# A change to a kernel

A Trainium2 kernel in Tile for eight cores. Each change is traced through the code before it is run; then its result is given, and at the end why.

## The inputs

From the reference program:

~~~python
D_MODEL = 1024
BATCH = 1
SEQ = 1024
DEPTH = 1
PLE_DIM = 256
D_FF = 2816
HG_HEADS = 8
HG_DK = 128
HG_DV = 128
HG_WIDTH = HG_HEADS * HG_DK
HG_VWIDTH = HG_HEADS * HG_DV
CHUNK = 64
POOL_WINDOWS = (2, 4, 8, 16)
POOL_GROUPS = 4
POOL_CH = 128
POOL_WIDTH = POOL_GROUPS * POOL_CH
IN_SIZES = (HG_WIDTH, HG_WIDTH, HG_VWIDTH, HG_VWIDTH, POOL_WIDTH, D_MODEL, D_MODEL)
IN_COLS = HG_WIDTH * 2 + HG_VWIDTH * 2 + POOL_WIDTH + 2 * D_MODEL
EPS = 1e-6
kernel_name = "hybrid_hgrn2_pool_macaron_block"
_drawn_inputs = setup_float32
def setup_float32(seed: int = 0) -> dict:
    key = jax.random.key(0)
    ks = jax.random.split(key, 26)
    L = DEPTH
    return {
        "x": jax.random.normal(ks[0], (BATCH, SEQ, D_MODEL), jnp.float32),
        "p": jax.random.normal(ks[1], (DEPTH, BATCH, SEQ, PLE_DIM), jnp.float32),
        "ffn1_norm": _gain(ks[2], (L, D_MODEL)),
        "ffn1_w1": _normal(ks[3], (L, D_MODEL, D_FF), D_MODEL),
        "ffn1_w3": _normal(ks[4], (L, D_MODEL, D_FF), D_MODEL),
        "ffn1_w2": _normal(ks[5], (L, D_FF, D_MODEL), D_FF),
        "mix_norm": _gain(ks[6], (L, D_MODEL)),
        "w_in": _normal(ks[7], (L, D_MODEL, IN_COLS), D_MODEL),
        "hgrn_lb": 0.1 * jax.random.normal(ks[8], (L + 1, HG_WIDTH), jnp.float32),
        "hgrn_onorm": _gain(ks[9], (L, HG_VWIDTH)),
        "w_branch_a": _normal(ks[10], (L, HG_VWIDTH, D_MODEL), HG_VWIDTH),
        "pool_w": _normal(ks[11], (L, POOL_GROUPS, POOL_CH, POOL_CH), POOL_CH),
        "pool_scale": _gain(ks[12], (L, POOL_WIDTH)),
        "w_branch_b": _normal(ks[13], (L, POOL_WIDTH, D_MODEL), POOL_WIDTH),
        "w_out": _normal(ks[14], (L, D_MODEL, D_MODEL), D_MODEL),
        "ffn2_norm": _gain(ks[15], (L, D_MODEL)),
        "ffn2_w1": _normal(ks[16], (L, D_MODEL, D_FF), D_MODEL),
        "ffn2_w3": _normal(ks[17], (L, D_MODEL, D_FF), D_MODEL),
        "ffn2_w2": _normal(ks[18], (L, D_FF, D_MODEL), D_FF),
        "ple_norm": _gain(ks[19], (L, D_MODEL)),
        "ple_w_gate": _normal(ks[20], (L, D_MODEL, D_MODEL), D_MODEL),
        "ple_w_proj": _normal(ks[21], (L, PLE_DIM, D_MODEL), PLE_DIM),
        "ple_post_norm": _gain(ks[22], (L, D_MODEL)),
        "final_norm": _gain(ks[23], (D_MODEL,)),
    }
def setup_float32(seed=0):
    import zlib
    import numpy as np
    out = dict(_drawn_inputs(seed))
    spreads = {}
    factors = {'ffn1_norm': 6.679,
     'mix_norm': 4.826,
     'hgrn_lb': 8.0,
     'hgrn_onorm': 99.517,
     'pool_scale': 79.926,
     'ffn2_norm': 27.494,
     'ple_norm': 200.0,
     'ple_post_norm': 200.0,
     'final_norm': 24.628}
    for name, (base, spread) in spreads.items():
        noise = np.random.default_rng([zlib.crc32(name.encode()), seed]).standard_normal(out[name].shape)
        drawn = base * np.exp(spread * noise) if base else spread * noise
        out[name] = __import__('jax').numpy.asarray(drawn.astype(out[name].dtype))
    for name, factor in factors.items():
        out[name] = (out[name] * factor).astype(out[name].dtype)
    return out
def setup_inputs():
    return {k: jnp.asarray(v).astype(jnp.bfloat16) for k, v in setup_float32(0).items()}
~~~

## The kernel

This version passes the check below. Parts that the changes do not touch are left out, as marked.

~~~python
import numpy as np
import ml_dtypes
import concourse.bass as bass
from concourse import mybir
from concourse.libnrt import PhysicalAddress
from concourse.replica_groups import get_dma_mask_from_physical, logical_to_physical_core_id
from concourse.kernels.custom_comms.operand import DstId, remote_transfer
BF = mybir.dt.bfloat16
F32 = mybir.dt.float32
ACT = mybir.ActivationFunctionType
OP = mybir.AluOpType
P = 128
EPS = 1e-6
GROUP = [list(range(8))]
NFF = 11
WINDOWS = (2, 4, 8, 16)
def input_shard_spec():
    ab = ("core_a", "core_b")
    return {
        "x": (None, ab, None),
        "p": (None, None, ("core_a", "core_b", "hbm"), None),
        "ffn1_w1": (None, None, "hbm"),
# ... lines 23 to 35 left out
NM = 8
def _shared_consts():
    s = np.arange(P)[:, None]
    t = np.arange(P)[None, :]
    parts = [np.eye(P), s <= t]
    for b in (64, 32, 16):
        ref = (t // (2 * b)) * 2 * b + b - 1
        parts.append(np.where(t > ref, (s > ref) & (s <= t), (s > t) & (s <= ref)))
    ref = (t // 16) * 16 + 7
    parts.append(1.0 * ((s > ref) & (s <= t)) - 1.0 * ((s > t) & (s <= ref)))
    parts.append(s > t)
    parts.append((s // 16 == t // 16) & (s <= t))
    return np.concatenate([np.asarray(a, np.float32) for a in parts], axis=1).astype(ml_dtypes.bfloat16)
NRANK = 6 * P + 3
# ... lines 50 to 66 left out
def kernel(tc, ins, outs):
    nc = tc.nc
    pe, act, dve, pool_e, sp = nc.tensor, nc.scalar, nc.vector, nc.gpsimd, nc.sync
    out = outs[0]
    cst_d = nc.inline_tensor(_shared_consts(), name="cst_tab")
    rk_d = nc.inline_tensor(_rank_consts(), name="rank_tab")
    ENG = mybir.EngineType
# ... lines 74 to 79 left out
    ):
        def K(name, shape, dt=BF, tag=None):
            return kp.tile(shape, dt, name=name, tag=tag or name)
        def lg(name, shape, dt=F32):
            return pb.tile(list(shape), dt, name=name, tag="lg")
        def sm(name, shape, dt=F32):
            return ps.tile(list(shape), dt, name=name, tag="sm")
        DEPTH = 3
        CLAMP = float(np.exp(80.0))
        def mm(o, l, r, start, stop):
            pe.matmul(o, lhsT=l, rhs=r, start=start, stop=stop)
# ... lines 91 to 93 left out
        xn = K("xn0", [P, 2, 1024], tag="xn")
        pool_e.dma_start(out=vec[:], in_=ins["ffn1_norm"][0].rearrange("(k c) -> k c", c=P))
        for c in range(2):
            for h in range(2):
# ... lines 98 to 105 left out
        SW = 4 * P + 4 + 32
# ... lines 107 to 110 left out
        def ld(out, in_):
            after, gate_on[0] = gate_on[0], None
            d = sp.dma_start(out=out, in_=in_)
            dep = lambda x: tc.add_manual_dep(d.ins, x.ins.name, mybir.DependencyInfo(
                mybir.DependencyClass.Sync, mybir.DependencyReason.DATA))
            if len(inflight) >= 6:
                dep(inflight[-(DEPTH if len(inflight) > 9 else 6)])
            if after is not None:
                dep(after)
            inflight.append(d)
        def bcast_row(dst, src):
            ld(dst, src.partition_broadcast(P).rearrange("q o c -> q (o c)"))
        lbr = K("lbr", [P, 2, 512], tag="qs")
        def small_loads():
            sp.dma_start(out=vec2[0:8, :], in_=ins["mix_norm"][0].rearrange("(k c) -> k c", c=P))
            sp.dma_start(out=vec2[8:16, :], in_=ins["ffn2_norm"][0].rearrange("(k c) -> k c", c=P))
            sp.dma_start(out=vec2[16:18, :], in_=ins["pool_scale"][0].rearrange("(k c) -> k c", c=P))
# ... lines 128 to 141 left out
        def load_down(n):
            a2 = ins["ffn%d_w2" % n][0]
            w2 = []
            for c in range(6):
                nk = 2 if c < 5 else 1
                t = K("w2_%d_%d" % (n, c), [P, nk, 1024], tag="w2_%d" % c)
                ld(t[:], a2[c * 256:c * 256 + nk * P, :].rearrange("(k p) c -> p k c", p=P))
                w2.append(t)
            return w2
# ... lines 151 to 159 left out
        def load_win(n, tags):
            w = 256 if n == "u" else 512
            cw = w // len(tags)
            ts = []
            for i, tag in enumerate(tags):
                t = K("win_%s%d" % (n, i), [P, 8, cw], tag=tag)
                step = 4 if cw == 512 else 8
                for kk in range(0, 8, step):
                    ld(t[:, kk:kk + step, :], wi[kk * P:(kk + step) * P, bass.ds(hb * w + (off[n] + i * cw), cw)].rearrange("(k p) c -> p k c", p=P))
                ts.append(t)
            return ts
        pool_e.memset(cst[:, 0, :], 0.0)
        pool_e.affine_select(out=cst[:, 0, :], in_=cst[:, 0, :], pattern=[[-1, P]], compare_op=OP.not_equal,
                             fill=1.0, base=0, channel_multiplier=1)
        onB = K("onB", [P, 512])
        win = {"f": load_win("f", ["win_f"])}
        ident = cst[:, 0, :]
        CP, CLEV, CD, CS, MSK = 1, slice(1, 5), 5, 6, 7
# ... lines 178 to 188 left out
        S = K("S", [P, 8, P])
# ... lines 190 to 194 left out
        dve.memset(S[:, 4:8], 0.0)
        onec, mhalf = st[:, 13:14], st[:, 14:15]
        act.activation(st[:, 12:13], onec, ACT.Copy)
        def vbc(r0, n, w):
            return vecT[:, r0:r0 + n].unsqueeze(2).to_broadcast([P, n, w])
        def hs_(h):
            return slice(h * P, (h + 1) * P)
# ... lines 202 to 206 left out
        with cc_cm as cc:
            sem_i = [0]
            def next_sem():
                sem_i[0] += 1
                return cc.sems[sem_i[0] - 1]
            def swap(*pairs):
                sems = [next_sem() for _ in pairs]
                for arm in tc.SwitchCoreId([ENG.Pool], n=128):
                    pa = PhysicalAddress.from_phys(arm.pa.phys ^ 1)
                    for sem, (dst, src) in zip(sems, pairs):
                        cc.remote_dma_fused([remote_transfer(
                            dst_ids=[DstId(rid=pa.rid, pnc=pa.pnc)], dma_engine_mask=0xFFFF,
                            remote_sem=sem.sem, src=src, dst=dst)])
                for sem, (dst, src) in zip(sems, pairs):
                    cc.wait_inc(sem, 16, acquire=[dst])
            def gather(dsts, srcs):
                sems = [[next_sem() for _ in range(2)] for _ in srcs]
                for arm in tc.SwitchCoreId([ENG.Pool], n=256):
                    rank, parity = arm.logical % 8, arm.pa.node_id % 2
                    base = arm.logical % 128 - rank
                    phys = [logical_to_physical_core_id(base + r, parity) for r in range(8)]
                    assert phys[rank] % 128 == arm.pa.phys % 128
                    masks = [get_dma_mask_from_physical(phys[r] % 128, phys[0] % 128) for r in range(8)]
                    for (near, far), dst, src in zip(sems, dsts, srcs):
                        if rank:
                            pa = PhysicalAddress.from_phys(phys[0])
                            cc.remote_dma_fused([remote_transfer(
                                dst_ids=[DstId(rid=pa.rid, pnc=pa.pnc)], dma_engine_mask=masks[rank],
                                remote_sem=(near if rank < 4 else far).sem, src=src, dst=dst[:, rank - 1, :])])
                        else:
                            cc.wait_inc(near, sum(m.bit_count() for m in masks[1:4]), acquire=[dst[:, 0:3, :]])
                            cc.wait_inc(far, sum(m.bit_count() for m in masks[4:]), acquire=[dst[:, 3:7, :]])
            def rpow(dst, mean):
                dve.tensor_scalar(dst, mean, EPS, None, OP.add)
                n = dst.shape[-1]
                pool_e.tensor_tensor(dst, dst, mhalf if n == 1 else mhalf.to_broadcast([P, n]), OP.pow)
            dgs = {}
            def r_diag(i, h):
                dg = wk.tile([P, 2, P], BF, name="dg", tag="dg")
                dve.tensor_scalar(dg[:, 0], ident, rcol[:, i, h:h + 1], None, OP.mult)
                dve.scalar_tensor_tensor(dg[:, 1], ident, rcol[:, i, h:h + 1], dg[:, 0], OP.mult, OP.subtract)
                dgs[h] = dg
            def r_bcast(h, rs):
                for n in range(2):
                    mm(rs[:, hs_(h)], onesf[:], dgs[h][:, n], n == 0, n == 1)
            def r_store(rs):
                act.activation(rbc[:, 0, :], rs[:, 0:256], ACT.Copy)
                act.activation(rbc[:, 1, :], rs[:, 0:256], ACT.Copy, scale=0.5)
# ... lines 255 to 258 left out
            def sq_x(h, c):
                sq = wk.tile([P, 512], BF, name="sqx", tag="sq3")
                act.activation(sq[:], xn[:, h, c * 512:(c + 1) * 512], ACT.Square, scale=1.0 / 32,
                               accum_out=st[:, h * 2 + c:h * 2 + c + 1])
# ... lines 263 to 287 left out
            def up_mm(w1, w3, m, pp, hs, which=(0, 1), ks=range(8), first=True, last=7):
                c = min(m // 2, 4)
                o = (m - 2 * c) * P
                for i in which:
                    w = (w1, w3)[i]
                    for k in ks:
                        mm(pp[:, i, hs], w[c][:, k, o:o + P], hT[:, k, hs], first and k == 0, k == last)
            pend = []
            def up_flush():
                while pend:
                    m, ab, sl, gT = pend.pop(0)
                    dve.tensor_tensor(gT[:, m, :], ab[:, 1, :], sl[:], OP.mult)
            def up_evac(m, pp, gT):
                ab = wk.tile([P, 2, 256], F32, name="ab", tag="ab")
                dve.tensor_tensor(ab[:], pp[:], rbc[:], OP.mult)
                sl = wk.tile([P, 256], F32, name="sl", tag="sl")
                act.activation(sl[:], ab[:, 0, :], ACT.Silu)
                up_flush()
                pend.append((m, ab, sl, gT))
            def new_pp():
                return sm("up", [P, 2, 256])
            ALL = slice(0, 256)
# ... lines 310 to 337 left out
            def send(acc, h, ch, snd, scale):
                cs = slice(ch * 4, ch * 4 + 4)
                sent[0] = act.activation(snd[:, h, cs, :], acc[:], ACT.Copy, scale=scale)
                if ch == 1:
                    swap(*[(r_x1[h * 2 + c][:], snd[:, h, c * 4:c * 4 + 4, :]) for c in range(2)])
            def keep(acc, h, ch, resid, xres, scale):
                cs = slice(ch * 4, ch * 4 + 4)
                if scale == 1.0:
                    dve.tensor_tensor(xres[:, h, cs, :], acc[:], resid[:, h, cs, :], OP.add)
                else:
                    dve.scalar_tensor_tensor(xres[:, h, cs, :], acc[:], scale, resid[:, h, cs, :], OP.mult, OP.add)
            sqs = {}
            sent = [None]
            def take(h, ch, xres, g0, add=True, n_act=0, square=True):
# ... lines 352 to 359 left out
                sq = wk.tile([P, 4, P], BF, name="nsq", tag="nsq")
# ... lines 361 to 363 left out
            def ss_mm(h, rs):
                for ch in range(2):
                    for d in range(4):
                        mm(rs[:, 256 + h:257 + h], sqs[h, ch][:, d, :], oneb[:], ch == 0 and d == 0, ch == 1 and d == 3)
            snd = K("snd1", [P, 2, 8, P], tag="xn")
            def down(h):
                def part(acc, ch, ms):
                    for d in range(4):
                        ds = slice((ch * 4 + d) * P, (ch * 4 + d + 1) * P)
                        for m in ms:
                            mm(acc[:, d, :], w2[m // 2][:, m % 2, ds], gT[:, m, hs_(h)], m == 0 and d == 0, m == NFF - 1 and d == 3)
# ... lines 375 to 410 left out
            def nat(w, h, n):
                t = sm("nat", [P, n])
                for k in range(8):
                    mm(t[:], hT[:, k, hs_(h)], w[:, k, :], k == 0, k == 7)
                return t
            rs = lg("rs", (P, 512))
            def r_col(i, h, rs):
                rpow(rcol[:, i, h:h + 1], rs[:, 256 + h:257 + h])
# ... lines 419 to 469 left out
            ES = K("ES", [P, 2, 512])
            kn = K("kn", [P, 2, 512])
            ke = K("ke", [P, 2, 512])
            E = K("E", [P, 8, 4, P], tag="win_f")
            Ep = K("Ep", [P, 2, 8, P], tag="w2_0")
            tot = K("tot", [P, 8], F32)
            UA = K("UA", [P, 4, P], F32, tag="UA")
            stt = K("stt", [P, SW])
            def sums():
                act.activation(kn[:], lf[:], ACT.Exp)
                dve.tensor_scalar(kn[:], kn[:], -1.0, 1.0, OP.mult, OP.add)
                for h in range(2):
                    sp_ = sm("sfx", [P, 512])
                    mm(sp_[:], cst[:, CS, :], lf[:, h], True, True)
                    act.activation(ES[:, h], sp_[:], ACT.Exp)
                    dve.tensor_tensor(ke[:, h], kn[:, h], ES[:, h], OP.mult)
                totp = sm("totp", [P, 8])
                for n in range(8):
                    mm(totp[:, n:n + 1], lf[:, n // 4, (n % 4) * P:(n % 4 + 1) * P], cst[:, CP, P - 1:P], True, True)
                act.activation(tot[:], totp[:], ACT.Exp)
# ... lines 490 to 493 left out
            def r05(n):
                return rbc[:, 1:2, :].to_broadcast([P, n, 256])
# ... lines 496 to 500 left out
            def dmat(h, e):
                dp = sm("dp", [P, 4, P])
                mm(dp[:], lf[:, h, e * P:(e + 1) * P], cst[:, CLEV, :], True, True)
                act.activation(E[:, h * 4 + e], dp[:], ACT.Exp)
            def ddiag(h):
                dp = sm("dp", [P, 4, P])
                for e in range(4):
                    mm(dp[:, e, :], lf[:, h, e * P:(e + 1) * P], cst[:, CD, :], True, True)
                for i, sgn in enumerate((1.0, -1.0)):
                    act.activation(Ep[:, i, h * 4:h * 4 + 4, :], dp[:], ACT.Exp, scale=sgn)
# ... lines 511 to 562 left out
            def og_mm(h, cols=range(2)):
                if h not in ogps:
                    ogps[h] = sm("ogp", [P, 512])
                for c in cols:
                    for k in range(8):
                        mm(ogps[h][:, c * 256:(c + 1) * 256], hT[:, k, hs_(h)], win["og"][c][:, k, :], k == 0, k == 7)
            def og_act(h):
                act.activation(tog[:, h], ogps[h][:], ACT.Tanh, scale=rh[:, h:h + 1])
                act.activation(sog[:, h], ogps[h][:], ACT.Copy, scale=rh[:, h:h + 1])
            def og_pool(h):
                pool_e.tensor_tensor(sog[:, h], sog[:, h], onB[:], OP.mult)
            def og_dve(h):
                dve.scalar_tensor_tensor(sog[:, h], tog[:, h], 1.0, sog[:, h], OP.add, OP.mult)
            hb_pool, hb_dve = [e_.partition_id() % 2 for e_ in (pool_e, dve)]
            pst_p, pst_d, pst_t = [
                r_st[:].rearrange("p (j h) c -> p h j c", h=2)[:, bass.ds(b_, 1)].rearrange("p o j c -> p (o j) c")
# ... lines 579 to 587 left out
            def state_coefs():
                pool_e.tensor_tensor(tmp[:], pst_p[:, 0:3, 512:516], actB[:, 0], OP.mult)
                pool_e.tensor_tensor(tmp[:], tmp[:], actB[:, 1], OP.add)
                pool_e.tensor_tensor(cf[:, 1, :], actB[:, 0, 1, :], tmp[:, 2, :], OP.mult)
                pool_e.tensor_tensor(cf[:, 0, :], actB[:, 0, 0, :], tmp[:, 2, :], OP.mult)
                pool_e.tensor_tensor(cf[:, 0, :], cf[:, 0, :], tmp[:, 1, :], OP.mult)
                pool_e.tensor_tensor(*bcl(1, pst_p))
            dmat(1, 1)
            og_mm(0, range(1))
# ... lines 597 to 604 left out
            KQ = [KQ01[:, 0], KQ01[:, 1], K("KQ2", [P, 8, P], tag="w2_5")[:]]
# ... lines 606 to 624 left out
            def gate_mul(t):
                for c in range(2):
                    dve.tensor_tensor(xga[:, c].rearrange("p (a b) -> p a b", a=2), t[c][:], r05(2), OP.mult)
            def gate_tanh(dst):
                for c in range(2):
                    act.activation(dst[:, c * 2:c * 2 + 2, :].rearrange("p a b -> p (a b)"), xga[:, c], ACT.Tanh)
# ... lines 631 to 665 left out
            for h in range(2):
                o_ps = lg("o_ps", (P, 4, P))
                ops.append(o_ps)
                for e in range(4):
# ... lines 670 to 672 left out
                    mm(o_ps[:, e, :], qt[:, h * 4 + e, :], (S0b if h == 0 else Sm)[:, e, :], False, True)
            pool_e.tensor_tensor(hl[:], pst_p[:, 0:3, 516:548], prev[:].unsqueeze(2).to_broadcast([P, 3, 32]), OP.mult)
            for jj in (1, 2):
                pool_e.tensor_tensor(hl[:, 0], hl[:, 0], hl[:, jj], OP.add)
            pool_e.tensor_tensor(pl[:, :, 0:16], pl[:, :, 0:16], hl[:, 0].rearrange("p (g t) -> p g t", g=2), OP.add)
            og_pool(1)
            for h in range(2):
                og_dve(h)
            def head_norm(h):
                for e in range(4):
                    sq = wk.tile([P, P], BF, name="osq", tag="osq")
                    act.activation(sq[:], ops[h][:, e, :], ACT.Square, scale=128.0 ** -0.5, accum_out=so[:, h, e:e + 1])
                rpow(so[:, h], so[:, h])
            otps = {}
            def head_out(h):
                for e in range(4):
                    dve.scalar_tensor_tensor(og[:, h, e, :], ops[h][:, e, :], so[:, h, e:e + 1], sog[:, h, e * P:(e + 1) * P], OP.mult, OP.mult)
            def head_send(h):
                otp = sm("otp", [P, 4, P], BF)
                for e in range(4):
                    pe.transpose(otp[:, e, :], og[:, h, e, :], ident)
                dve.tensor_copy(osnd[:, h], otp[:])
                swap((r_o[:, h], osnd[:, h]))
            def mix():
                mp = sm("mix", [P, 2, 256])
                for g in range(2):
                    mm(mp[:, g, :], pw[:, g, :], pl[:, g, :], True, True)
                for g in range(2):
                    sent[0] = act.activation(osm[:, g, :], mp[:, g, :], ACT.Copy, scale=vecT[:, 24 + g:25 + g])
                swap((r_m[:], osm[:]))
# ... lines 703 to 726 left out
            gate_mul(gbp)
            gate_tanh(sgb)
            t2 = K("t2", [P, 4, 256], F32, tag="w2_3")
            yb = [sm("yb", [P, 2, 256]) for _ in range(2)]
            for c in range(4):
                cs = hs_(c)
                for k in range(4):
                    mm(yb[c // 2][:, c % 2, :], wb[:, k, cs], osm[:, k, :] if k < 2 else r_m[:, k - 2, :], k == 0, k == 3)
            for c in range(4):
                dve.scalar_tensor_tensor(t2[:, c, :], sgb[:, c, :], 1.0, yb[c // 2][:, c % 2, :], OP.add, OP.mult)
            ya = [lg("ya", (P, 4, P)) for _ in range(2)]
            def ya_mm(h, src, k0, cs=range(4)):
                for c in cs:
                    for k in range(4):
                        mm(ya[h][:, c, :], wa[:, k0 + k, hs_(c)], src[:, h, k, :], (k0, c, k) == (0, 0, 0), (k0, c, k) == (4, 3, 3))
            def y_out(h):
                t1 = wk.tile([P, 4, P], F32, name="ty1", tag="ab")
                dve.scalar_tensor_tensor(t1[:], sga[:, :, hs_(h)], 1.0, ya[h][:], OP.add, OP.mult)
                dve.tensor_tensor(yT[:, :, hs_(h)], t1[:], t2[:, :, hs_(h)], OP.add)
            ya_mm(0, osnd, 0)
            ya_mm(1, osnd, 0, range(2))
            ya_mm(0, r_o, 4)
            y_out(0)
            ya_mm(1, osnd, 0, range(2, 4))
            ya_mm(1, r_o, 4)
            y_out(1)
            ep = []
            def ep_mm(n, ks):
                if n == len(ep):
                    ep.append(sm("ep", [P, 512]))
                for k in ks:
                    mm(ep[n][:], pT[:, k, :], wp[:, k, n * 512:(n + 1) * 512], k == 0, k == 1)
            def wout(h):
                accs = [sm("acc", [P, 4, P]) for _ in range(2)]
                def part(ch, ks):
                    for k in ks:
                        for d in range(4):
                            mm(accs[ch][:, d, :], wo[:, k, (ch * 4 + d) * P:(ch * 4 + d + 1) * P], yT[:, k, hs_(h)], k == 0 and d == 0, k == 3 and d == 3)
                for ch in range(2):
                    part(ch, range(4))
                    send(accs[ch], h, ch, snd2, 0.5)
                    if h == 0:
                        keep(accs[ch], 0, ch, x1, x2, 0.5)
                    else:
                        take(0, ch, x2, 16, n_act=1, square=False)
                        if ch == 1:
                            for c in range(2):
                                keep(accs[c], 1, c, x1, x2, 0.5)
            wout(0)
            wout(1)
            gate_on[0] = sent[0]
            for t, l in zip((w1n, w3n), load_up(2, (2, 3, 4))):
                t.extend(l)
            w2n = load_down(2)
            bcast_row(gpost[:], ins["ple_post_norm"][0:1, :])
            bcast_row(gple[:], ins["ple_norm"][0:1, :])
            bcast_row(gfin[:], ins["final_norm"].rearrange("(o c) -> o c", o=1))
            for ch in range(2):
                act.activation(sqs[0, ch][:], x2[:, 0, ch * 4:ch * 4 + 4, :], ACT.Square)
            ev = K("ev", [P, 1024], tag="kT")
            for n in range(2):
                ep_mm(n, range(2))
            ex = K("ex", [P, 1024], F32, tag="win_v")
            for n in range(2):
                act.activation(ex[:, n * 512:(n + 1) * 512], ep[n][:], ACT.Copy)
            x2b = K("x2b", [P, 2, 8, P], tag="xT")
            gT = K("gT2", [P, NFF, 256], tag="gT")
            NS = 4
            pps = [lg("up", (P, 2, 256)) if m == 2 else new_pp() for m in range(NS)]
            rs = lg("rs", (P, 512))
            for ch in range(2):
                take(1, ch, x2, 16, n_act=1)
            for h in range(2):
                for ks in (range(4), (5, 6, 7, 4)):
                    for m in range(3):
                        up_mm(w1n, w3n, m, pps[m], hs_(h), (0,), ks, last=4)
                for m in range(NS):
                    up_mm(w1n, w3n, m, pps[m], hs_(h), (1,) if m < 3 else (0, 1))
                    if m == 1:
                        ss_mm(h, rs)
                        r_col(2, h, rs)
                        r_diag(2, h)
            pps.append(new_pp())
            for h in range(2):
                r_bcast(h, rs)
            r_store(rs)
            up_mm(w1n, w3n, NS, pps[NS], ALL)
            for m in range(NS + 1):
                up_evac(m, pps[m], gT)
            for m in range(NS + 1, NFF):
                pp = new_pp()
                up_mm(w1n, w3n, m, pp, ALL)
                up_evac(m, pp, gT)
                if m == 5:
                    for n in range(2):
                        sq = wk.tile([P, 512], BF, name="sqe", tag="sq3")
                        act.activation(sq[:], ex[:, n * 512:(n + 1) * 512], ACT.Square, scale=1.0 / 32, accum_out=st[:, 9 + n:10 + n])
                if m == 6:
                    dve.tensor_tensor(st[:, 6:7], st[:, 9:10], st[:, 10:11], OP.add)
                    rpow(st[:, 8:9], st[:, 6:7])
                if m == 7:
                    dve.tensor_scalar(st[:, 8:9], st[:, 8:9], 0.5, None, OP.mult)
                if m in (8, 9):
                    act.activation(x2b[:, m - 8], x2[:, m - 8], ACT.Copy)
            up_flush()
            dve.scalar_tensor_tensor(ev[:], ex[:], st[:, 8:9], gpost[:], OP.mult, OP.mult)
            wg = []
            for i in range(4):
                t = K("wg%d" % i, [P, 8, 256], tag=("w1_0", "w3_0", "w1_1", "w3_1")[i])
                ld(t[:], ins["ple_w_gate"][0][:, i * 256:(i + 1) * 256].rearrange("(k p) c -> p k c", p=P))
                wg.append(t)
            w2 = w2n
            osd = K("osd", [P, 2, 512], tag="sga")
            x3 = K("x3", [P, 1024], F32, tag="win_q")
            h3 = K("h3", [P, 1024], tag="qs")
            h3T = K("h3T", [P, 8, P], tag="kn")
            s3 = K("s3", [P, 8], F32)
            def down2(c0, w, other):
                tok = bass.ds(P - phb * P if other else phb * P, P)
                dp = sm("dn", [P, w])
                for m in range(NFF):
                    mm(dp[:], gT[:, m, tok], w2[m // 2][:, m % 2, c0:c0 + w], m == 0, other and m == NFF - 1)
                if not other:
                    x2v = x2b[:].rearrange("p h d t -> p d h t")
                    hsel = bass.ds(phb, 1)
                    n = w // P
                    for i in range(n):
                        mm(dp[:, i * P:(i + 1) * P], x2v[:, c0 // P + i, hsel, :].rearrange("p o t -> p (o t)"), ident, False, i == n - 1)
                return dp
            for n in range(2):
                dp = down2(n * 512, 512, True)
                act.activation(osd[:, n, :], dp[:], ACT.Copy)
                swap((r_x3[n], osd[:, n, :]))
            cuts = (0, 256, 512, 768, 896, 1024)
            qr = [slice(a, b) for a, b in zip(cuts, cuts[1:])]
            gp = [lg("gp", (P, 256)) if i < 2 else sm("gp", [P, qr[i].stop - qr[i].start]) for i in range(5)]
            def gate(i, ks):
                for k in ks:
                    w = wg[min(i, 3)][:, k, :]
                    mm(gp[i][:], h3T[:, k, :], w if i < 3 else w[:, hs_(i - 3)], k == 0, k == 7)
            def x3_q(q, dp):
                qs_ = slice(q * 256, (q + 1) * 256)
                dve.tensor_tensor(x3[:, qs_], dp[:], r_x3[q // 2][:, (q % 2) * 256:(q % 2) * 256 + 256], OP.add)
                dve.tensor_tensor(h3[:, qs_], x3[:, qs_], gple[:, qs_], OP.mult)
                sq = wk.tile([P, 512], BF, name="sq3", tag="sq3")
                act.activation(sq[:, 0:256], x3[:, qs_], ACT.Square, scale=1.0 / 16, accum_out=s3[:, q:q + 1])
            def tr_q(q):
                h3p = sm("h3p", [P, 2, P], BF)
                for d in range(2):
                    pe.transpose(h3p[:, d, :], h3[:, (q * 2 + d) * P:(q * 2 + d + 1) * P], ident)
                dve.tensor_copy(h3T[:, q * 2:q * 2 + 2, :], h3p[:])
            def x3e(n):
                ns = slice(n * 512, (n + 1) * 512)
                dve.tensor_tensor(x3[:, ns], x3[:, ns], ev[:, ns], OP.add)
            x3_q(0, down2(0, 256, False))
            x3_q(1, down2(256, 256, False))
            tr_q(0)
            x3_q(2, down2(512, 256, False))
            tr_q(1)
            x3_q(3, down2(768, 256, False))
            tr_q(2)
            dve.scalar_tensor_tensor(s3[:, 4:5], s3[:, 0:1], 4 * EPS, s3[:, 1:2], OP.add, OP.add)
            gate(0, range(4))
            gate(1, range(4))
            dve.scalar_tensor_tensor(s3[:, 5:6], s3[:, 4:5], s3[:, 2:3], s3[:, 3:4], OP.add, OP.add)
            pool_e.tensor_tensor(s3[:, 5:6], s3[:, 5:6], mhalf, OP.pow)
            tr_q(3)
            for ks in (range(4, 6), range(6, 8)):
                for i in range(2):
                    gate(i, ks)
            for i in range(2, 5):
                gate(i, range(8))
            x3e(0)
            x3e(1)
            x4 = K("x4", [P, 1024], F32, tag="x1")
            th = K("th", [P, 1024], tag="xn")
            xg = K("xg", [P, 1024], tag="win_v")
            s4 = K("s4", [P, 8], F32)
            def th_q(i):
                act.activation(th[:, qr[i]], gp[i][:], ACT.Tanh, scale=s3[:, 5:6])
            def sq_q(n, ns):
                sq = wk.tile([P, 512], BF, name="sq4", tag="sq3")
                act.activation(sq[:, 0:ns.stop - ns.start], x4[:, ns], ACT.Square, scale=1.0 / 32, accum_out=s4[:, n:n + 1])
            def xg_h(eng, n):
                n2 = slice(n * 512, (n + 1) * 512)
                eng.tensor_tensor(xg[:, n2], x4[:, n2], gfin[:, n2], OP.mult)
            def mul(i):
                dve.tensor_tensor(th[:, qr[i]], th[:, qr[i]], ev[:, qr[i]], OP.mult)
            def add(i):
                dve.tensor_tensor(x4[:, qr[i]], x3[:, qr[i]], th[:, qr[i]], OP.add)
            for i in range(3):
                th_q(i)
            mul(0)
            mul(1)
            add(0)
            sq_q(0, qr[0])
            add(1)
            xg_h(pool_e, 0)
            th_q(3)
            th_q(4)
            mul(2)
            add(2)
            mul(3)
            mul(4)
            add(3)
            add(4)
            sq_q(1, qr[1])
            sq_q(2, slice(512, 896))
            sq = wk.tile([P, 512], BF, name="sq4", tag="sq3")
            dve.scalar_tensor_tensor(sq[:, 0:P], x4[:, qr[4]], 1.0 / 1024, x4[:, qr[4]], OP.mult, OP.mult, accum_out=s4[:, 3:4])
            dve.scalar_tensor_tensor(s4[:, 4:5], s4[:, 3:4], EPS, s4[:, 0:1], OP.add, OP.add)
            dve.scalar_tensor_tensor(s4[:, 5:6], s4[:, 4:5], s4[:, 1:2], s4[:, 2:3], OP.add, OP.add)
            pool_e.tensor_tensor(s4[:, 5:6], s4[:, 5:6], mhalf, OP.pow)
            xg_h(dve, 1)
            res = K("res", [P, 2, 512], tag="yT")
            for n in range(2):
                ns = slice(n * 512, (n + 1) * 512)
                dve.tensor_scalar(res[:, n], xg[:, ns], s4[:, 5:6], None, OP.mult)
            gather([every[:, 0], every[:, 1]], [res[:, 0], res[:, 1]])
        with tc.If(pid == 0):
            for n in range(2):
                o = out[0, :, n * 512:(n + 1) * 512]
                sp.dma_start(out=o[0:P, :], in_=res[:, n])
            for n in range(2):
                o = out[0, :, n * 512:(n + 1) * 512]
                for a, b in ((1, 4), (4, 8)):
                    sp.dma_start(out=o[a * P:b * P, :].rearrange("(r p) f -> p r f", p=P), in_=every[:, n, a - 1:b - 1, :])
~~~

## The check

Each version is built for the chip and then run in the instruction-level simulator with its race detector on. The run must end, and the outputs must be finite and agree with the reference within bounds. A version can fail by a data race, a semaphore race, a deadlock, NaN or inf, wrong values, a read of memory that it has not written, or a refusal by the build. The simulator fills memory that was never written with NaN and refuses most reads of bytes that still belong to an earlier tile. Tile gives a tile its slot at its first write; tiles of one tag take their slots in the order in which the code first writes them, while other ready work may be reordered; a deadlock over slots is found when the kernel is built.

## Change 1, to the kernel above

~~~diff
--- before.py
+++ after.py
@@ -930,18 +930,18 @@
             mul(4)
             add(3)
             add(4)
+            dve.tensor_scalar(s4[:, 4:5], s4[:, 0:1], EPS, None, OP.add)
             sq_q(1, qr[1])
             sq_q(2, slice(512, 896))
             sq = wk.tile([P, 512], BF, name="sq4", tag="sq3")
             dve.scalar_tensor_tensor(sq[:, 0:P], x4[:, qr[4]], 1.0 / 1024, x4[:, qr[4]], OP.mult, OP.mult, accum_out=s4[:, 3:4])
-            dve.scalar_tensor_tensor(s4[:, 4:5], s4[:, 3:4], EPS, s4[:, 0:1], OP.add, OP.add)
-            dve.scalar_tensor_tensor(s4[:, 5:6], s4[:, 4:5], s4[:, 1:2], s4[:, 2:3], OP.add, OP.add)
-            pool_e.tensor_tensor(s4[:, 5:6], s4[:, 5:6], mhalf, OP.pow)
+            dve.scalar_tensor_tensor(s4[:, 5:6], s4[:, 4:5], s4[:, 1:2], s4[:, 3:4], OP.add, OP.add)
+            pool_e.tensor_scalar(s4[:, 6:7], s4[:, 2:3], s4[:, 5:6], -0.5, OP.add, OP.pow)
             xg_h(dve, 1)
             res = K("res", [P, 2, 512], tag="yT")
             for n in range(2):
                 ns = slice(n * 512, (n + 1) * 512)
-                dve.tensor_scalar(res[:, n], xg[:, ns], s4[:, 5:6], None, OP.mult)
+                dve.tensor_scalar(res[:, n], xg[:, ns], s4[:, 6:7], None, OP.mult)
             gather([every[:, 0], every[:, 1]], [res[:, 0], res[:, 1]])
         with tc.If(pid == 0):
             for n in range(2):
~~~

### Trace

1. Hunk by line, all in the final-norm tail:
   - A new DVE `tensor_scalar` writes `s4[:, 4:5]` from `s4[:, 0:1]` plus EPS. It sits before `sq_q(1, ...)`.
   - The two old DVE `scalar_tensor_tensor` lines become one, writing `s4[:, 5:6]` from columns 4, 1 and 3.
   - The Pool `tensor_tensor` pow in place on column 5 becomes a Pool `tensor_scalar`. It reads column 2 with column 5 as pointer scalar and -0.5 as immediate, and writes column 6.
   - The two `res` lines read column 6 instead of 5.
   - No PSUM, pool tag, explicit semaphore or tile shape changes.

2. Does the new early line read a written column? `sq_q(0, qr[0])` runs `act.activation(sq[:, 0:ns.stop - ns.start], x4[:, ns], ACT.Square, scale=1.0 / 32, accum_out=s4[:, n:n + 1])` with n = 0, and stands after `add(0)`, above the new line. Column 0 is therefore written by ScalarE earlier in the trace, and Tile derives the ScalarE-to-DVE wait from that access. The old code took the same ScalarE result into a DVE line further down.

3. Could the early line stall into a cycle? It waits only on `sq_q(0)`, which needs `add(0)`, which needs `mul(0)`, `th_q(0)` and `x3e`. All of these precede it. `sq_q(1)` and `sq_q(2)` need `add(1)` to `add(4)`, which are DVE work ahead of it. Nothing it waits on depends on it. The tag `sq3` is also untouched: its first-write order is still `sq_q(0)`, `sq_q(1)`, `sq_q(2)`, then the DVE square. No deadlock follows.

4. Is the sum the same? Old: column 4 = s3 + EPS + s0; column 5 = column 4 + s1 + s2; pow. New: column 4 = s0 + EPS. Then `dve.scalar_tensor_tensor(s4[:, 5:6], s4[:, 4:5], s4[:, 1:2], s4[:, 3:4], OP.add, OP.add)` gives s0 + EPS + s1 + s3. The Pool line adds s2: s2 + s0 + EPS + s1 + s3. Each of the four terms and EPS occurs once.
   Spans: qr[0] = 0:256, qr[1] = 256:512, 512:896, and qr[4] = 896:1024. Together they cover 1024 columns, scaled by (1/32)² = 1/1024 or by 1/1024 directly. Only fp32 rounding order differs.

5. Is the order of operands in the Pool line right? The printed use `dve.tensor_scalar(kn[:], kn[:], -1.0, 1.0, OP.mult, OP.add)` turns exp(lf) into 1 - exp(lf), so the form is (in op0 scalar1) op1 scalar2. Here that is (s2 + column 5) pow -0.5, the wanted inverse root. The base is a sum of squares plus a positive EPS, so no NaN arises from a zero or negative base. The exponent matches what the name `mhalf` implies; its fill is in lines left out.

6. Are the writes ordered? Column 5 is written on DVE and read on Pool as a pointer scalar; column 2 comes from ScalarE `sq_q(2)`; column 6 goes from Pool to the DVE `res` lines. All are accesses to the tile `s4` through engine operands, so Tile tracks them, the scalar operand included, as it must for `scale=s3[:, 5:6]`. On DVE itself the column 4 to column 5 read is same-engine. The Trainium skill's VectorE page warns that the DRAIN does not make such a read safe, but Tile sets the semaphore for that dependence, and the old 4-to-5 chain had the same form.

7. Is any stale column read? `K("s4", [P, 8], F32)` has columns 0 to 7, so 6:7 is in range. Its writer is the Pool line; the only readers are the two `dve.tensor_scalar(res[:, n], xg[:, ns], s4[:, 6:7], None, OP.mult)` lines below it. No remaining line reads column 5 expecting the root.

8. Is the Pool instruction legal? All operands are SBUF fp32 `[P, 1]`, with no PSUM, which GpSimd could not reach. Input, pointer scalar and output lie on the same 128 partitions, so no Q7 core reads another's partitions. Pow on Pool is already used through `tensor_tensor`. Pow as the second operation of a Pool `tensor_scalar`, with one pointer and one immediate, has no printed precedent, and the Trainium skill does not say whether the build takes it. The mixing of pointer and immediate does occur on DVE, as in `dve.scalar_tensor_tensor(sog[:, h], tog[:, h], 1.0, ...)` only for the immediate and `ev` for the pointer. This point stays open as a residual risk, without a line showing refusal.

9. Neighbours: `xg_h(dve, 1)` has two SBUF inputs, so it can contend with the Pool line for the shared port. That costs time, not correctness. `xg_h(pool_e, 0)` writes `xg` columns 0:512, read only by `res`, with the dependence unchanged.

10. Weighing: values, order, bounds and slots all close. The riskiest new access is the Pool read of column 5 as a pointer scalar, closed by Tile's tracking of the DVE line that writes it. The one remaining doubt is a build refusal of the fused add and pow on Pool. The forecast is that the version passes.

Verdict before the run: it passes the check (chance of passing: 83 in 100).

### Result

The version was refused by the build.

~~~text
AssertionError: tensor_scalar on nc.gpsimd: op0=add and op1=pow must each be one of bypass, add, subtract, mult, max, min, is_equal, is_gt, is_ge, is_le, is_lt, the Pool engine's TENSOR_SCALAR op set (neuron-cc: NCC_IXCG966 "Instruction engine check failed (Pool)"; a bit-vector op pair is a Vector-engine-only form there, NCC_IBIR766). not_equal and the bit-vector ops run on nc.vector.tensor_scalar; divide, pow, mod and abs_max on neither engine's tensor_scalar
~~~

## Trying a fix

The message names a `tensor_scalar` on `nc.gpsimd` with op0=add and op1=pow. Of the two, add is in the printed Pool set and pow is not; the last sentence rules pow out on the Vector engine's `tensor_scalar` as well. The only such line is the one change 1 brought in, `pool_e.tensor_scalar(s4[:, 6:7], s4[:, 2:3], s4[:, 5:6], -0.5, OP.add, OP.pow)`. Step 8 left this form open but did not call it refused. The other printed powers, in `rpow` and on `s3[:, 5:6]`, are Pool `tensor_tensor` calls with `mhalf`. A repair can add column 2 to column 5 and then take the power in that accepted form. Doing both on Pool keeps the early EPS line and the single late DVE sum, so only the fusion is given up.

~~~diff
--- before.py
+++ after.py
@@ -937,5 +937,6 @@
             dve.scalar_tensor_tensor(sq[:, 0:P], x4[:, qr[4]], 1.0 / 1024, x4[:, qr[4]], OP.mult, OP.mult, accum_out=s4[:, 3:4])
             dve.scalar_tensor_tensor(s4[:, 5:6], s4[:, 4:5], s4[:, 1:2], s4[:, 3:4], OP.add, OP.add)
-            pool_e.tensor_scalar(s4[:, 6:7], s4[:, 2:3], s4[:, 5:6], -0.5, OP.add, OP.pow)
+            pool_e.tensor_tensor(s4[:, 6:7], s4[:, 2:3], s4[:, 5:6], OP.add)
+            pool_e.tensor_tensor(s4[:, 6:7], s4[:, 6:7], mhalf, OP.pow)
             xg_h(dve, 1)
             res = K("res", [P, 2, 512], tag="yT")
~~~

Both operations now have printed Pool `tensor_tensor` precedents: add on `hl` and `tmp`, pow with `mhalf` on `s3[:, 5:6]`. Column 6 gets s2 plus column 5, then its inverse root, before `res` reads it. The second Pool line reads the first one's output on the same partitions, and Tile tracks it. No tile, slot or semaphore of the exchange is added. The remaining risk is a later fault that the build refusal hid; none shows in the columns. Chance of passing: 95 in 100.

The patched version passed the check.

The run confirms that the build takes the add and the pow as two Pool `tensor_tensor` lines and that the values pass; the patched version was not run on a chip. The patch cures the fault. It gives up only the fusion on Pool: the early EPS line, the single late DVE sum and the root in column 6 stay. The printed code shows no other place to mend.

## Why change 1 failed

What an engine may compute is fixed per instruction: both operations of a Pool `tensor_scalar` have to be in that instruction's own set, and the build asserts this from the operation names. Shapes, memory and ordering play no part. Before the change the final-norm root was `pool_e.tensor_tensor(s4[:, 5:6], s4[:, 5:6], mhalf, OP.pow)`, with the exponent as a tensor operand, so the `tensor_scalar` rule did not touch it.

On a chip. The build refuses this version, so no program exists and nothing reaches a chip.

The trace in hindsight. Step 8 reached the right place and left it open: "Pow as the second operation of a Pool `tensor_scalar`, with one pointer and one immediate, has no printed precedent". It had taken `tensor_tensor` pow as partial support, and step 10 forecast a pass, although the legality of the new pair was never established. The printed code gave a hint: `rpow` adds EPS with `dve.tensor_scalar(dst, mean, EPS, None, OP.add)`, then issues a separate Pool `tensor_tensor` with `mhalf`. A fused add and pow would have saved an instruction there, yet every pow printed in the kernel before the change is a `tensor_tensor`. That is a warning rather than proof. The patched version keeps to that form, with the add as a Pool line of its own.

Step 8 also cited `dve.scalar_tensor_tensor` lines as precedent for mixed scalars, which is another instruction on another engine. Each of those lines carries a single scalar, an immediate in one and a pointer in the other, so neither mixes the two. Step 5 settled the order of operands, not whether the operations are allowed. The recounts in steps 4 and 7 hold: the spans 256, 256, 384 and 128 make 1024, and column 6 is in range. Step 3 overstates one need without harm: `sq_q(2, slice(512, 896))` reads what `add(2)` and `add(3)` write, and of the squares only the DVE one needs `add(4)`.

To carry over. When a change moves an operation to another instruction or another engine, check each operation of the new line against the set that this instruction accepts on this engine. That one instruction accepts an operation there does not show that another does, as with pow in the Pool `tensor_tensor` and `tensor_scalar` here.
